# Normalised chunked delta-rule recurrence block with pooling and gated embedding

A Trainium2 kernel in Tile, and a series of changes to it. Each change is traced through the code, then its result is given.

The kernel splits fp32 operands into high and low `F32R` parts and forms the large input and output products from three matmuls each. For each of the `NJ = 8` row groups, `prepare` scales keys and receptances on VectorE, `scores` forms masked score blocks, `invert` solves the 32×32 triangular blocks as a generator of 31 steps, `gather` assembles the inverse and `recur` walks `NCH = 8` chunks of 64 steps. While group `j` is in `recur`, the steps of `invert(j + 1)` and the projection matmuls pulled by `pump` fill the gaps. Scratch tiles in `rw` share tags with one, two or four slots, DRAM tiles carry layout changes, and PE instructions are kept in program order while `pin[0]` is set. Finished rows go to `yd`, are read back by `load_y`, and feed the output projection, the gate and the final norm.

## The inputs

The reference program's inputs, by name, type and shape:

~~~text
x: float32 [1, 512, 2048]
p: float32 [1, 1, 512, 256]
norm_g: float32 [1, 2048]
w_in: float32 [1, 2048, 6272]
mu: float32 [1, 3200]
w0: float32 [1, 1024]
w_up: float32 [1, 64, 1024]
a0: float32 [1, 1024]
a_up: float32 [1, 64, 1024]
v0: float32 [0, 1024]
v_down: float32 [0, 1024, 32]
v_up: float32 [0, 32, 1024]
k_k: float32 [1, 1024]
k_a: float32 [1, 1024]
r_k: float32 [1, 16, 64]
ln_w: float32 [1, 1024]
ln_b: float32 [1, 1024]
w_pool: float32 [1, 4, 256, 256]
pool_scale: float32 [1, 1024]
w_out: float32 [1, 2048, 2048]
w_ple: float32 [1, 256, 2048]
w_pg: float32 [1, 2048, 2048]
b_pg: float32 [1, 2048]
final_g: float32 [2048]
~~~

## The kernel

This version passes the check below. Parts that the changes do not touch are left out, as marked.

~~~python
import math
from contextlib import ExitStack
import concourse.bass as bass
import concourse.tile as tile
from concourse import mybir
from concourse.masks import make_identity
from concourse._compat import with_exitstack
F32 = mybir.dt.float32
F32R = mybir.dt.float32r
I32 = mybir.dt.int32
AF = mybir.ActivationFunctionType
ALU = mybir.AluOpType
P = 128
T = 512
D = 2048
KT = D // P
NT = T // P
DR = 1024
NJ = DR // P
LORA = 64
C = 64
NCH = T // C
DPLE = 256
WINDOWS = (2, 4, 8, 16)
O_R, O_K, O_V, O_L, O_G = 0, DR, 2 * DR, 3 * DR, 3 * DR + 128
O_U, O_GP = O_G + DR, O_G + 2 * DR
KAPPA = math.exp(-0.5)
CK = 4
@with_exitstack
def trunk_kernel(ctx: ExitStack, tc: tile.TileContext, x, p, norm_g, w_in, mu, w0, w_up, a0, a_up,
                 k_k, k_a, r_k, ln_w, ln_b, w_pool, pool_scale, w_out, w_ple, w_pg, b_pg, final_g, out):
    nc = tc.nc
    PSUM = bass.MemoryType.PSUM
    x, p, w_in, w_out, w_ple, w_pg = x[0], p[0, 0], w_in[0], w_out[0], w_ple[0], w_pg[0]
    out = out[0]
    cst = ctx.enter_context(tc.tile_pool(name="cst", bufs=1))
    dram = ctx.enter_context(tc.tile_pool(name="dram", bufs=2, space=bass.MemoryType.DRAM))
    wp = ctx.enter_context(tc.tile_pool(name="wp", bufs=4))
    hp = ctx.enter_context(tc.tile_pool(name="hp", bufs=1))
    s2 = ctx.enter_context(ExitStack())
    psA = s2.enter_context(tc.tile_pool(name="psA", bufs=2, space=PSUM))
    psM = s2.enter_context(tc.tile_pool(name="psM", bufs=3, space=PSUM))
    sx = ctx.enter_context(ExitStack())
    xp = sx.enter_context(tc.tile_pool(name="xp", bufs=4))
    psX = sx.enter_context(tc.tile_pool(name="psX", bufs=3, space=PSUM))
    xs = []
    def load_x(tt, parts):
        xt = xp.tile([P, D], F32, name=f"xt{tt}", tag="xt")
        w_ = D // parts
        for i in range(parts):
            nc.sync.dma_start(out=xt[:, i * w_:(i + 1) * w_], in_=x[tt * P:(tt + 1) * P, i * w_:(i + 1) * w_])
        xs.append(xt)
    load_x(0, 4)
    ngr = xp.tile([KT, P], F32, name="ngr", bufs=1)
    nc.sync.dma_start(out=ngr, in_=norm_g[0].rearrange("(r c) -> r c", c=P))
    load_x(1, 4)
    epsr = cst.tile([P, 1], F32, name="epsr")
    nc.gpsimd.memset(epsr, 1e-6)
    warm = cst.tile([P, 1], F32, name="warm")
    nc.scalar.activation(warm, epsr, AF.Sqrt)
    ident = cst.tile([P, P], F32, name="ident")
    make_identity(nc, ident)
    def keep_if(ap, pattern, cmp, base, mult, fill=0.0):
        nc.gpsimd.affine_select(out=ap, in_=ap, pattern=pattern, compare_op=cmp, fill=fill,
                                base=base, channel_multiplier=mult)
    blkf = xp.tile([P, P], F32, name="blkf", bufs=1)
# ... lines 67 to 69 left out
    blk = cst.tile([P, P], F32R, name="blk")
    nc.vector.tensor_copy(blk, blkf)
    seg = cst.tile([P, T], F32, name="seg")
    nc.gpsimd.memset(seg, 1.0)
    nc.gpsimd.memset(seg.rearrange("p (c t) -> p c t", t=C)[:, :, 0:1], 0.0)
    msk = cst.tile([P, 3, C], F32, name="msk")
# ... lines 76 to 80 left out
    i32 = cst.tile([P, 8, 32], F32, name="i32")
# ... lines 82 to 92 left out
    prow = xp.tile([nr, P], F32, name="prow", bufs=1)
    prm = cst.tile([P, nr], F32, name="prm")
    ngc = cst.tile([P, KT], F32, name="ngc")
    dprm = cst.tile([P, 25 + 9 * 8], F32, name="dprm")
    def pc(n_, i):
        return prm[:, col[n_] + i:col[n_] + i + 1]
    def dp(o, i):
        return dprm[:, o + i:o + i + 1]
    hhi = hp.tile([P, KT, T], F32R, name="hhi", tag="ahi")
    hlo = hp.tile([P, KT, T], F32R, name="hlo", tag="alo")
    def wsplit(src, kt, n, nm):
        raw = wp.tile([P, kt, n], F32, name=f"raw_{nm}", tag="raw")
        nc.sync.dma_start(out=raw, in_=src)
        hi = wp.tile([P, kt, n], F32R, name=f"whi_{nm}", tag="whi")
        lo = wp.tile([P, kt, n], F32R, name=f"wlo_{nm}", tag="wlo")
        nc.scalar.copy(hi, raw)
        nc.vector.tensor_tensor(lo, raw, hi.bitcast(F32), ALU.subtract)
        return hi, lo
    def split(hi, lo, src):
        c_ = nc.scalar.copy(hi, src)
        nc.vector.tensor_tensor(lo, src, hi.bitcast(F32), ALU.subtract)
        return c_
    def rsqrt(y, v, t):
        nc.vector.tensor_scalar(y.bitcast(I32), v.bitcast(I32), -0.5, float(0x5F3759DF), ALU.mult, ALU.add)
        nc.vector.tensor_scalar(v, v, -0.5, None, ALU.mult)
        for _ in range(3):
            if v.shape[-1] * v.shape[1] == 1:
                nc.vector.scalar_tensor_tensor(t, y, v, y, ALU.mult, ALU.mult)
            else:
                nc.vector.tensor_tensor(t, y, v, ALU.mult)
                nc.vector.tensor_tensor(t, t, y, ALU.mult)
            nc.vector.scalar_tensor_tensor(y, t, 1.5, y, ALU.add, ALU.mult)
    pin = [False]
    def mm(*a, **k):
        i = nc.tensor.matmul(*a, **k)
        return tc.keep_in_program_order(i) if pin[0] else i
    def tr(*a):
        i = nc.tensor.transpose(*a)
        return tc.keep_in_program_order(i) if pin[0] else i
    def mm3(ps, wh, wl, xh, xl, first, last):
        mm(ps, wh, xh, start=first, stop=False)
        mm(ps, wh, xl, start=False, stop=False)
        return mm(ps, wl, xh, start=False, stop=last)
    plan, ready = [], {}
    def plan_cols(c0, nm):
        for c in range(KT // CK):
            plan.append((nm, c, w_in[c * CK * P:(c + 1) * CK * P, c0:c0 + P].rearrange("(k p) n -> p k n", p=P), CK, P))
    def chunk(nm, c, ahead=2):
        while (nm, c) not in ready or ahead > 0:
            if (nm, c) in ready:
                ahead -= 1
            if not plan:
                break
            n_, c_, src, kt, w_ = plan.pop(0)
            if (n_, c_) not in ready:
                ready[n_, c_] = wsplit(src, kt, w_, f"{n_}_{c_}")
        return ready.pop((nm, c))
    yd = dram.tile([KT, P, T], F32, name="yd", bufs=1)
    LORD = (2, "l", "l", "l", "l", 3)
# ... lines 152 to 154 left out
    EC = 512
# ... lines 156 to 164 left out
    pled = dram.tile([T, D], F32, name="pled", bufs=1)
# ... lines 166 to 185 left out
    def load_l():
        n_, c_, src, kt, w_ = plan.pop(0)
        raw = wp.tile([P, kt, w_], F32, name=f"raw_{n_}_{c_}", tag="raw")
        nc.sync.dma_start(out=raw, in_=src)
        lraw.append(raw)
# ... lines 191 to 198 left out
    WPOS, SPOS = (5, 7, 9, 11), (5, 10)
    def stats(tt, parts=2):
        w_ = D // parts
        ss = xp.tile([P, parts], F32, name=f"ss{tt}", tag="ss")
        for i in range(parts):
            cs = slice(i * w_, (i + 1) * w_)
            junk = xp.tile([P, w_], F32, name=f"junk{tt}_{i}", tag=f"junk{i % 2}", bufs=2)
# ... lines 206 to 210 left out
        rs = xp.tile([P, 1], F32, name=f"rs{tt}", tag="rs")
# ... lines 212 to 221 left out
    pt = psM.tile([P, T], F32, name="pt_prm", tag="m")
# ... lines 223 to 225 left out
    zl = psA.tile([P, T], F32, name="zl", tag="acc")
    def half(hf):
        return slice(256 * hf, 256 * hf + 256)
    def xt_half(hf, d):
        hc = half(hf)
        pt = (psM, psX)[d % 2].tile([P, T], F32, name=f"pt_h{hf}_{d}", tag="mx"[d % 2])
        for i in range(2):
            src = xs[2 * hf + i][:, d * P:(d + 1) * P]
            nc.tensor.transpose(pt[:, i * P:(i + 1) * P], src, ident)
        nc.scalar.activation(hhi[:, d, hc], pt[:, 0:256], AF.Copy, scale=ngc[:, d:d + 1])
        nc.vector.scalar_tensor_tensor(hlo[:, d, hc], pt[:, 0:256], ngc[:, d:d + 1], hhi[:, d, hc].bitcast(F32),
                                       ALU.mult, ALU.subtract)
    def z_half(hf, d):
        hc = half(hf)
        wh, wl = wl_[d // CK]
        mm3(zl[:, hc], wh[:, d % CK, :], wl[:, d % CK, :], hhi[:, d, hc], hlo[:, d, hc], d == 0, d == KT - 1)
    wl_ = []
    for d in range(KT):
        xt_half(0, d)
        if d in WPOS:
            c = len(wl_)
            wh = wp.tile([P, CK, P], F32R, name=f"whi_l_{c}", tag="whi")
            wl = wp.tile([P, CK, P], F32R, name=f"wlo_l_{c}", tag="wlo")
# ... lines 249 to 257 left out
    pt = psM.tile([P, T], F32, name="pt_prm", tag="m")
# ... lines 259 to 262 left out
    for g, win in enumerate(WINDOWS):
        t_ = cst.tile([P, win], F32, name=f"rc{g}")
# ... lines 265 to 267 left out
    def derived(o, n_, cnt, m_, a_):
        nc.vector.tensor_scalar(dprm[:, o:o + cnt], prm[:, col[n_]:col[n_] + cnt], m_, a_, ALU.mult, ALU.add)
# ... lines 270 to 280 left out
    pp = spp.enter_context(tc.tile_pool(name="pp", bufs=2))
    s2a = ctx.enter_context(ExitStack())
    rw = s2a.enter_context(tc.tile_pool(name="rw", bufs=1))
    psS = s2a.enter_context(tc.tile_pool(name="psS", bufs=1, space=PSUM))
    psY = s2a.enter_context(tc.tile_pool(name="psY", bufs=2, space=PSUM))
    pin[0] = True
    wab = {}
    def load_ab(j):
        jc = slice(j * P, (j + 1) * P)
        w2 = []
        for nm, src in (("u", w_up), ("a", a_up)):
            raw = rw.tile([P, P], F32, name=f"{nm}r{j}", tag=f"l{nm}r")
            for h in range(2):
                nc.scalar.dma_start(out=raw[64 * h:64 * h + 64, :], in_=src[0, :, jc])
            w2.append((raw, rw.tile([P, P], F32R, name=f"{nm}s{j}", tag=f"l{nm}s")))
        wab[j] = w2
    load_ab(0)
    sbd = [rw.tile([P, P], F32, name=f"sbd{i}") for i in range(2)]
    zsp = [rw.tile([P, P], F32, name=f"zs{i}") for i in range(2)]
    uaz = [rw.tile([P, P], F32R, name=f"uaz{i}") for i in range(2)]
# ... lines 301 to 304 left out
    def shifted(ps, dst, mi):
        nc.scalar.activation(dst, ps, AF.Copy, scale=dp(0, mi))
        nc.vector.scalar_tensor_tensor(dst[:, 1:T], ps[:, 0:T - 1], pc("mu", mi), dst[:, 1:T], ALU.mult, ALU.add)
    def silu2(ps, dst):
        nc.scalar.activation(dst, ps, AF.Tanh, scale=0.5)
        nc.vector.scalar_tensor_tensor(dst, dst, 1.0, ps, ALU.add, ALU.mult)
    la = rw.tile([P, T], F32, name="la", tag="t", bufs=4)
    shifted(zl, la, 24)
    nc.scalar.activation(la[0:64, :], la[0:64, :], AF.Tanh)
    lal = rw.tile([P, T], F32R, name="lal")
    hh = []
    for nm, rows in (("u", slice(0, 64)), ("a", slice(64, 128))):
        dup = rw.tile([P, T], F32, name=f"dup_{nm}", tag="t", bufs=4)
        for h in range(2):
            nc.scalar.dma_start(out=dup[64 * h:64 * h + 64, :], in_=la[rows, :])
        t_ = rw.tile([P, T], F32R, name=f"{nm}hh")
# ... lines 321 to 326 left out
    def zcols(ps, nm):
        for c in range(KT // CK):
            wh, wl = chunk(nm, c)
            for k in range(CK):
                kk = c * CK + k
                mm3(ps, wh[:, k, :], wl[:, k, :], hhi[:, kk, :], hlo[:, kk, :], kk == 0, kk == KT - 1)
                place[0] = 3 * (kk + 1)
                yield 3
    def pool_unit(n):
        g, i = n // 4, n % 2
        win = WINDOWS[g]
        ps = psA.tile([P, T], F32, name=f"zb{n}", tag="acc")
        yield from zcols(ps, f"b{n}")
        if n % 4 < 2:
            u_ = pp.tile([P, T], F32, name=f"u{n}", tag="u")
# ... lines 342 to 344 left out
            while w_ < win:
                n_ = pp.tile([P, T], F32, name=f"sw{n}_{w_}", tag="sw")
# ... lines 347 to 351 left out
            if i == 0:
                dhl[g] = (pp.tile([P, 2, T], F32R, name=f"dh{g}", tag="dh", bufs=1),
                          pp.tile([P, 2, T], F32R, name=f"dl{g}", tag="dl", bufs=1))
# ... lines 355 to 358 left out
        sgp = pp.tile([P, T], F32, name=f"sgp{n}", tag="sgp", bufs=1)
        silu2(ps, sgp)
        pq = psM.tile([P, T], F32, name=f"pp{n}", tag="m")
# ... lines 362 to 369 left out
    def embed_unit(ec):
        ws = [chunk(f"e{ec}_{k}", 0) for k in range(2)]
        for tt in range(NT):
            ts_ = slice(tt * P, (tt + 1) * P)
            pq = (psA, psM)[tt % 2].tile([P, EC], F32, name=f"pple{ec}_{tt}", tag=("acc", "m")[tt % 2])
# ... lines 375 to 382 left out
            t_ = pp.tile([P, EC], F32, name=f"ple{ec}_{tt}", tag=("u", "sw")[tt % 2])
# ... lines 384 to 386 left out
    def stream():
        for kind, nm, j in jobs:
# ... lines 389 to 394 left out
            if kind == "p":
                for k in range(2):
                    pt = psM.tile([P, T], F32, name=f"ppt{k}", tag="m")
                    for tt in range(NT):
                        tr(pt[:, tt * P:(tt + 1) * P], pn[0][:, tt, k * P:(k + 1) * P], ident)
                    a_ = rw.tile([P, T], F32R, name=f"phi{k}", tag=("sk", "sr")[k], bufs=2)
                    b_ = rw.tile([P, T], F32R, name=f"plo{k}", tag=("sv", "sg")[k], bufs=2)
# ... lines 402 to 405 left out
            ps = psA.tile([P, T], F32, name=f"z{nm}{j}", tag="acc")
            yield from zcols(ps, f"{nm}{j}")
            t_ = rw.tile([P, T], F32, name=f"s{nm}{j}", tag=f"s{nm}", bufs=2)
# ... lines 409 to 415 left out
    def pump(n):
        debt[0] += n
        while debt[0] > 0:
            c = next(big, None)
            if c is None:
                debt[0] = 0
                return
            debt[0] -= c
    def pump_to(n):
        debt[0] += n
        unit, half = sum(HC), HC[2]
        off = (place[0] + debt[0]) % unit
        debt[0] += min((-off, half - off, unit - off), key=abs)
        pump(0)
    def need(nm, j):
        while (nm, j) not in zt:
            if next(big, None) is None:
                assert (nm, j) in zt
        return zt[nm, j]
    pws, kks, late = {}, {}, [None]
    H1, H2, H3, H4, H5, HE = 6, 12, 20, 8, 13, 40
    def decay_and_rate(j):
        (ur, us), (ar_, as_) = wab.pop(j)
        for raw, st, z_, lo, hi in ((ur, us, uaz[0], slice(64, 128), slice(0, 64)),
                                    (ar_, as_, uaz[1], slice(0, 64), slice(64, 128))):
            nc.scalar.copy(st, raw)
            nc.scalar.copy(z_[hi, :], raw[hi, :])
            nc.vector.tensor_tensor(st[lo, :], raw[lo, :], st[lo, :].bitcast(F32), ALU.subtract)
        ps = psM.tile([P, T], F32, name=f"pu{j}", tag="m")
        mm(ps, us, uhh, start=True, stop=False)
        mm(ps, uaz[0], lal, start=False, stop=True)
        sig = rw.tile([P, T], F32, name=f"sig{j}", tag="t", bufs=4)
        nc.scalar.activation(sig, ps, AF.Tanh, scale=0.5, bias=dp(81, j))
        nc.vector.tensor_scalar(sig, sig, 0.5, 0.5, ALU.mult, ALU.add)
        nc.vector.tensor_tensor_scan(sig, seg, sig, 0.0, ALU.mult, ALU.add)
        pw = rw.tile([P, NCH, C + 1], F32, name=f"pw{j}", tag="pw", bufs=2)
        ipw = rw.tile([P, NCH, C], F32, name=f"ipw{j}", tag="ipw")
        nc.gpsimd.memset(pw[:, :, 0:1], 1.0)
        sig3 = sig.rearrange("p (c t) -> p c t", t=C)
        nc.scalar.activation(pw[:, :, 1:C + 1], sig3, AF.Exp, scale=-KAPPA)
        nc.scalar.activation(ipw, sig3, AF.Exp, scale=KAPPA)
        ps = psM.tile([P, T], F32, name=f"pa{j}", tag="m")
        mm(ps, as_, ahh, start=True, stop=False)
        mm(ps, uaz[1], lal, start=False, stop=True)
        tha = rw.tile([P, T], F32, name=f"tha{j}", tag="tha")
        nc.scalar.activation(tha, ps, AF.Tanh, scale=0.5, bias=dp(25, j))
        pws[j] = (pw, ipw, tha)
    st_ = {}
    def prepare_key(j):
        k_ = need("k", j)
        kk = rw.tile([P, T], F32, name=f"kk{j}", tag="kk")
        nc.scalar.activation(kk, k_, AF.Square, scale=pc("k_k", j))
        kqh = rw.tile([P, T], F32R, name=f"kqh{j}", tag="t", bufs=4)
        kql = rw.tile([P, T], F32R, name=f"kql{j}", tag="t", bufs=4)
        split(kqh, kql, kk)
        kks[j] = (kk, kqh, kql)
    def norm_key(j):
        kk, kqh, kql = kks[j]
        ps = psM.tile([P, T], F32, name=f"pss{j}", tag="m")
        mm(ps, blk, kqh, start=True, stop=False)
        mm(ps, blk, kql, start=False, stop=True)
        late[0] = nc.vector.tensor_scalar(kk, ps, 1e-24, None, ALU.max)
    def scale_key(j):
        k_, kk = need("k", j), kks[j][0]
        nc.vector.reciprocal(kk, kk)
        nc.vector.scalar_tensor_tensor(kk, k_, pc("k_k", j), kk, ALU.mult, ALU.mult)
        kks[j] = kk
    def prepare(j):
        k_, r_, v_ = need("k", j), need("r", j), need("v", j)
        pw, ipw, tha = pws.pop(j)
        kk = kks.pop(j)
        if j + 1 < NJ:
            load_ab(j + 1)
        ar = rw.tile([P, NCH // 2, 4, C], F32, name=f"ar{j}", tag="ar", bufs=2)
        bk = rw.tile([P, NCH // 2, 4, C], F32, name=f"bk{j}", tag="bk")
        k4 = kk.rearrange("p (q c t) -> p q c t", c=2, t=C)
        pw4 = pw.rearrange("p (q c) t -> p q c t", c=2)
        i4 = ipw.rearrange("p (q c) t -> p q c t", c=2)
        kp = rw.tile([P, T], F32, name=f"kp{j}", tag="kp")
        nc.vector.tensor_scalar(kp, tha, dp(33, j), dp(41, j), ALU.mult, ALU.add)
        nc.vector.tensor_tensor(kp, kp, k_, ALU.mult)
        nc.vector.tensor_scalar(tha, tha, 0.5, 0.5, ALU.mult, ALU.add)
        nc.vector.tensor_tensor(ar[:, :, 0::3, :], r_.rearrange("p (q c t) -> p q c t", c=2, t=C),
                                pw4[:, :, :, 1:C + 1], ALU.mult)
        nc.vector.tensor_tensor(bk[:, :, 0::3, :], kp.rearrange("p (q c t) -> p q c t", c=2, t=C), i4, ALU.mult)
        nc.vector.scalar_tensor_tensor(ar[:, :, 1:3, :], k_.rearrange("p (q c t) -> p q c t", c=2, t=C), dp(89, j),
                                       pw4[:, :, :, 0:C], ALU.mult, ALU.mult)
        nc.vector.tensor_tensor(kk, kk, tha, ALU.mult)
        made = nc.vector.tensor_tensor(bk[:, :, 1:3, :], k4, i4, ALU.mult)
        with tc.issue_after(made.ins):
            nc.vector.scalar_tensor_tensor(kp, r_, dp(49, j), kp, ALU.mult, ALU.mult)
            if gates:
                gates.pop()()
        kph = rw.tile([P, T], F32R, name=f"kph{j}", tag="t", bufs=4)
        kpl = rw.tile([P, T], F32R, name=f"kpl{j}", tag="t", bufs=4)
        split(kph, kpl, kp)
        bkd = dram.tile([P, NCH * P], F32, name=f"bkd{j}", tag="bkd")
        nc.sync.dma_start(out=bkd, in_=bk.rearrange("p q s c -> p (q s c)"))
        st_[j] = dict(pw=pw, ar=ar, bk=bk, bkd=bkd, v_=v_, kp=(kph, kpl))
    bkn = rw.tile([P, NCH, P], F32, name="bkn")
    def turn_key(j, hf):
        cs = slice(4 * hf, 4 * hf + 4)
        nc.vector.transpose(bkn[:, cs, :].rearrange("p c (b k) -> p (c b) k", k=32),
                            st_[j]["bg"][:, cs, :, :].rearrange("p c b k -> p (c b) k"))
    def scores(j):
        ar, bk, v_ = (st_[j][n_] for n_ in ("ar", "bk", "v_"))
        kph, kpl = st_[j].pop("kp")
        mt = rw.tile([P, 2, 8, 2, C], F32, name=f"mt{j}", tag="mt", bufs=2)
        pm = [[psM.tile([P, T], F32, name=f"pm{j}_{par}0", tag="m"),
               psY.tile([P, T], F32, name=f"pm{j}_{par}1", tag="y")] for par in range(2)]
        for par in range(2):
            for q in range(4):
                for h in range(2):
                    rows = slice(64 * h, 64 * h + 64)
                    mm(pm[par][h][:, q * P:(q + 1) * P], bk[rows, q, 2 * par:2 * par + 2, :],
                       ar[rows, q, 2 * par:2 * par + 2, :], start=True, stop=True)
        for par in range(2):
            for h in range(2):
                nc.vector.tensor_tensor(mt[:, par, h::2, :, :],
                                        pm[par][h].rearrange("p (u a t) -> p u a t", u=4, a=2),
                                        msk[:, par:par + 2, :].unsqueeze(1).to_broadcast([P, 4, 2, C]), ALU.mult)
        ps = psM.tile([P, T], F32, name=f"pbo{j}", tag="m")
        mm(ps, blk, kph, start=True, stop=False)
        mm(ps, blk, kpl, start=False, stop=True)
        bv = rw.tile([P, T], F32, name=f"bv{j}", tag="bv", bufs=2)
        nc.vector.tensor_tensor(bv, ps, v_, ALU.mult)
        nd = dram.tile([2, 2, 8, 32, 32], F32, name=f"nd{j}", tag="nd")
# ... lines 543 to 549 left out
        for i in range(2):
            t_ = rw.tile([P, 16, 32], F32, name=f"n32{j}_{i}", tag=("kk", "kp")[i])
            n_ = nc.sync.dma_start(out=t_, in_=nd[:, :, :, 16 * i:16 * i + 16, :].rearrange(
                "a b u r c -> (a b u) r c").unsqueeze(0).to_broadcast([4, 32, 16, 32]))
            nb.append(t_)
        bg = rw.tile([P, NCH, 4, 32], F32, name=f"bg{j}", tag="bk")
        with tc.issue_after(n_.ins):
            for q in range(4):
                nc.sync.dma_start(out=bg[32 * q:32 * q + 32],
                                  in_=st_[j]["bkd"].rearrange("(b k) (c q i) -> q k c b i", b=4, q=4, i=32)[q])
        st_[j].update(mt=mt, nb=nb, bv=bv, bg=bg)
    def invert(j):
        nb = st_[j].pop("nb")
        xw = rw.tile([P, 8, 32], F32, name=f"xw{j}", tag="xw")
        tm = rw.tile([P, 8, 32], F32, name=f"tm{j}", tag="tm")
        for s in range(31):
            n_, w_ = s // 4 + 1, 31 - s
            xin = i32 if s == 0 else xw
            nc.vector.tensor_tensor(tm[:, 0:n_, 0:w_], xin[:, 0:n_, s:s + 1].to_broadcast([P, n_, w_]),
                                    nb[s // 16][:, s % 16:s % 16 + 1, s + 1:32].to_broadcast([P, n_, w_]), ALU.mult)
            if s == 0:
                nc.gpsimd.tensor_copy(xw, i32)
            nc.vector.tensor_tensor(xw[:, 0:n_, s + 1:32], xw[:, 0:n_, s + 1:32], tm[:, 0:n_, 0:w_], ALU.add)
            yield
        xd = dram.tile([2, 2, 8, 8, 4, 32], F32, name=f"xd{j}", tag="xd")
        for q in range(4):
            nc.sync.dma_start(out=xd[:, :, :, :, q, :].rearrange("a b u i c -> (a b u) i c"),
                              in_=xw[32 * q:32 * q + 32])
        x1 = rw.tile([P, 8, C], F32, name=f"x1{j}", tag="x1", bufs=2)
        nc.gpsimd.memset(x1, 0.0)
        for par in range(2):
            pb = 64 * (1 - par)
            for b in range(2):
                nc.sync.dma_start(out=x1[pb + 32 * b:pb + 32 * b + 32, :, 32 * b:32 * b + 32],
                                  in_=xd[par, b].rearrange("u i q c -> (i q) u c"))
        st_[j]["x1"] = x1
    def gather(j):
        d = st_[j]
        v_, mt = d.pop("v_"), d["mt"]
        if j + 1 < NJ:
            prepare_key(j + 1)
            decay_and_rate(j + 1)
        uv = rw.tile([P, NCH, P], F32, name=f"uv{j}", tag="uv")
        ps = psY.tile([P, T], F32, name=f"pv{j}", tag="y")
        for tt in range(NT):
            tr(ps[:, tt * P:(tt + 1) * P], v_[:, tt * P:(tt + 1) * P], ident)
        pv = ps.rearrange("p (t c) -> p t c", c=P)
        nc.scalar.copy(uv[0:64, 0::2, :], pv[0:64])
        nc.scalar.copy(uv[64:128, 1::2, :], pv[64:128])
        if j == 0:
            turn_key(0, 0)
            turn_key(0, 1)
        pump(H4)
        d.update(uv=uv)
        if j + 1 < NJ:
            norm_key(j + 1)
        pump(H5)
        pump(HX)
        x1 = d["x1"]
        def units(fn):
            for u in range(8):
                for par in range(2):
                    fn(u, par, 64 * (1 - par))
        y1 = rw.tile([P, 8, 32], F32, name=f"y1{j}", tag="tm")
        with tc.issue_after(late[0].ins):
            yt = [nc.vector.transpose(y1[pb:pb + 32], x1[pb:pb + 32, :, 0:32]) for pb in (0, 64)]
        with tc.issue_after(yt[0].ins), tc.issue_after(yt[1].ins):
            end = normed.pop()() if normed else yt[1]
        if j + 1 < NJ:
            with tc.issue_after(yt[0].ins), tc.issue_after(end.ins):
                scale_key(j + 1)
        ps3 = psM.tile([P, 8, 32], F32, name=f"pq2{j}", tag="m")
        units(lambda u, par, pb: mm(ps3[pb + 32:pb + 64, u, :],
                                                  mt[pb:pb + 32, par, u, 1 - par, 32:64],
                                                  y1[pb:pb + 32, u, :], start=True, stop=True,
                                                  tile_position=(pb, pb + 32)))
        q2t = rw.tile([P, 8, 32], F32, name=f"q2{j}", tag="xw")
        with tc.high_priority(offset=HP):
            for pb in (0, 64):
                nc.scalar.copy(q2t[pb + 32:pb + 64], ps3[pb + 32:pb + 64])
        psv = psM.tile([P, 8, C], F32, name=f"pmv{j}", tag="m")
        units(lambda u, par, pb: mm(psv[pb:pb + 64, u, :], mt[64 - pb:128 - pb, par, u, 1 - par, :],
                                    uv[64 - pb:128 - pb, 2 * (u // 2) + par, 64 * (u % 2):64 * (u % 2) + 64],
                                    start=True, stop=True))
        ps4 = psM.tile([P, 8, 32], F32, name=f"px2{j}", tag="m")
        units(lambda u, par, pb: mm(ps4[pb:pb + 32, u, :], q2t[pb + 32:pb + 64, u, :],
                                                  x1[pb + 32:pb + 64, u, 32:64], start=True, stop=True,
                                                  tile_position=(pb + 32, pb)))
        for pb in (0, 64):
            nc.scalar.copy(x1[pb:pb + 32, :, 32:64], ps4[pb:pb + 32])
        mv = rw.tile([P, 4, P], F32, name=f"mv{j}", tag="mv")
        nc.scalar.copy(zsp[0][64:128, :].rearrange("p (h t) -> p h t", h=2), psv[64:128, 0:2, :])
        nc.scalar.copy(mv.rearrange("p q (h t) -> p (q h) t", h=2), psv)
        d["mv"] = mv
        pump(H1)
        if pending:
            gates.append(pending.pop()())
        pump(H1)
    def recur(j, work, between):
        d = st_.pop(j)
        pw, ar, mt, bv, uv, mv, x1 = (d[n_] for n_ in ("pw", "ar", "mt", "bv", "uv", "mv", "x1"))
        hop = [0]
        HC1, HC2, HC3 = HC
        lead = [None]
        def step():
            hop[0] += 1
            if hop[0] > HS:
                with tc.issue_after(lead[0].ins):
                    for _ in range(HN):
                        next(work, None)
        ysb = rw.tile([P, NT, P], F32, name=f"ysb{j}", tag="t", bufs=4)
        pys = {}
        for ch in range(NCH):
            par, q = ch % 2, ch // 2
            pb = 64 * (1 - par)
            cur, nxt = sbd[ch % 2], sbd[(ch + 1) % 2]
            pcc = pw[:, ch, C:C + 1]
            sl = slice((ch % 4) * P, (ch % 4 + 1) * P)
            if ch % 4 == 0:
                pys[ch // 4] = psY.tile([P, T], F32, name=f"py{j}_{ch}", tag="y")
            py = pys[ch // 4]
            zs = zsp[par]
            if ch > 0:
                mm(py[:, sl], ar[:, q, 2 * par:2 * par + 2, :], cur, start=ch in (1, 4), stop=True,
                                 skip_group_check=True)
                with tc.high_priority(offset=HP):
                    lead[0] = nc.vector.tensor_tensor(zs[pb:pb + 64], py[pb:pb + 64, sl], mv[pb:pb + 64, q, :],
                                                      ALU.add)
                step()
                pump(HC1)
            if ch == NCH - 1 and j + 1 < NJ:
                with tc.issue_after(lead[0].ins):
                    turn_key(j + 1, 0)
                    turn_key(j + 1, 1)
            psu = psS.tile([P, T], F32, name=f"pu{j}_{ch}", tag="s")
            mm(psu[:, 0:P], x1[:, 2 * q:2 * q + 2, :], zs, start=True, stop=True)
            for h in range(2):
                hc = slice(64 * h, 64 * h + 64)
                with tc.high_priority(offset=HP):
                    nc.scalar.copy(uv[pb:pb + 64, ch, hc], psu[hc, hc])
            step()
            pump(HC2)
            if ch < NCH - 1:
                pss = psS.tile([P, T], F32, name=f"ps{j}_{ch}", tag="s")
                mm(pss[:, 0:P], bkn[:, ch, :], uv[:, ch, :], start=True, stop=True)
                for h in range(2):
                    hc = slice(64 * h, 64 * h + 64)
                    with tc.high_priority(offset=HP):
                        if ch == 0:
                            lead[0] = nc.vector.tensor_scalar(nxt[hc, hc], pss[hc, hc], pcc[hc], None, ALU.mult)
                        else:
                            lead[0] = nc.vector.scalar_tensor_tensor(nxt[hc, hc], pss[hc, hc], pcc[hc], s0p[hc, :],
                                                                     ALU.mult, ALU.add)
                s0p = rw.tile([P, C], F32, name=f"s0p{j}_{ch}", tag="s0p", bufs=2)
                pcn = pw[:, ch + 1, C:C + 1]
                if ch < NCH - 2:
                    for h in range(2):
                        hc = slice(64 * h, 64 * h + 64)
                        nc.gpsimd.tensor_scalar(s0p[hc, :], nxt[hc, hc], pcn[hc], None, ALU.mult)
            if ch == NCH - 1:
                for c0 in range(0, NCH, 4):
                    py = pys[c0 // 4]
# ... lines 712 to 720 left out
                    for pr in range(2):
                        yr = slice(64 * pr, 64 * pr + 64)
                        nc.scalar.copy(ysb[yr, c0 // 2:c0 // 2 + 2, :], py4[yr, pr::2, :])
            step()
            if ch == 0:
                between()
            else:
                pump(HC3)
        for _ in work:
            pass
        st = rw.tile([P, 8, 6], F32, name=f"st{j}", tag="st")
        mvr = rw.tile([P, 8, 2], F32, name=f"mvr{j}", tag="mvr")
        y8 = ysb.rearrange("p q (h c) -> p (q h) c", h=2)
        for i in range(8):
            nc.vector.bn_stats(st[:, i, :], y8[:, i, :])
        for i in range(8):
            nc.vector.bn_aggr(mvr[:, i, :], st[:, i, :])
        rs8 = rw.tile([P, 8, 1], F32, name=f"rs8{j}", tag="rs8")
        ve8 = rw.tile([P, 8, 1], F32, name=f"ve8{j}", tag="ve8")
        nc.vector.tensor_scalar(ve8, mvr[:, :, 1:2], 64e-5, None, ALU.add)
        nt8 = rw.tile([P, 8, 1], F32, name=f"nt8{j}", tag="nt8")
        rsqrt(rs8, ve8, nt8)
        def scale():
            for i in range(8):
                last = nc.vector.tensor_scalar(y8[:, i, :], y8[:, i, :], mvr[:, i, 0:1], rs8[:, i, :],
                                               ALU.subtract, ALU.mult)
            return last
        if j + 1 < NJ:
            normed.append(scale)
        else:
            scale()
        def finish():
            sg = need("g", j)
            ps = psM.tile([P, T], F32, name=f"pyt{j}", tag="m")
            for tt in range(NT):
                tr(ps[:, tt * P:(tt + 1) * P], ysb[:, tt, :], ident)
            yo = rw.tile([P, T], F32, name=f"yo{j}", tag="t", bufs=4)
            nc.scalar.activation(yo, ps, AF.Identity, scale=dp(57, j), bias=dp(65, j))
            def gate_out():
                nc.vector.tensor_tensor(yo, yo, bv, ALU.add)
                nc.vector.tensor_tensor(yo, yo, sg, ALU.mult)
                nc.scalar.dma_start(out=yd[j], in_=yo)
            return gate_out
        pending.append(finish)
    HC, HT, HX = (6, 9, 9), 130, 13
    HS, HN = 5, 2
    HP = 1000
    pending, normed, gates = [], [], []
    need("k", 0)
    need("r", 0)
    prepare_key(0)
    decay_and_rate(0)
    norm_key(0)
    scale_key(0)
    prepare(0)
    pump(H3)
# ... lines 777 to 782 left out
    for j in range(NJ):
        def between():
            pump(H3 if j + 1 < NJ else HC[2])
            if j + 1 < NJ:
                scores(j + 1)
                pump_to(H2)
        if j + 1 == NJ:
            pn.append(rw.tile([P, NT, DPLE], F32, name="pn", tag="ar", bufs=2))
            for h in range(2):
                nc.scalar.dma_start(out=pn[0][:, 2 * h:2 * h + 2, :],
                                    in_=p[256 * h:256 * h + 256, :].rearrange("(t p) q -> p t q", p=P))
        if j + 1 < NJ:
            prepare(j + 1)
        elif gates:
            gates.pop()()
        recur(j, invert(j + 1) if j + 1 < NJ else iter(()), between)
        if j + 1 < NJ:
            gather(j + 1)
    pump(HE)
    pending.pop()()()
    s2a.close()
    psB = ctx.enter_context(tc.tile_pool(name="psB", bufs=3, space=PSUM))
    lp = ctx.enter_context(tc.tile_pool(name="lp", bufs=1))
    sy = ctx.enter_context(ExitStack())
    ymp = sy.enter_context(tc.tile_pool(name="ymp", bufs=1))
    yhi = ymp.tile([P, KT, T], F32R, name="yhi")
    ylo = ymp.tile([P, KT, T], F32R, name="ylo")
    AHEAD = 6
    def load_y(k):
        t_ = ymp.tile([P, T], F32, name=f"yin{k}", tag="yin", bufs=AHEAD)
        nc.scalar.dma_start(out=t_, in_=yd[k])
        split(yhi[:, k, :], ylo[:, k, :], t_)
    for k in order[:AHEAD]:
# ... lines 816 to 818 left out
    x2hi = hp.tile([P, KT, T], F32R, name="x2hi", tag="ahi")
    x2lo = hp.tile([P, KT, T], F32R, name="x2lo", tag="alo")
    x2d = dram.tile([T, D], F32, name="x2d", bufs=1)
    KEEP, LATE = 8, 4
    TP = 40
    nacc = [0]
    def acc_tile(nm):
        nacc[0] += 1
        pool, tag = (psB, "accb") if nacc[0] % 5 in (1, 2, 3) else (psA, "acc")
        return pool.tile([P, EC], F32, name=nm, tag=tag)
    def proj(w, hi_, lo_, ec, nm, ks=range(KT), tts=range(NT), keep=None, aside=None):
        acc = {tt: acc_tile(f"acc_{nm}{ec}_{tt}") for tt in tts}
        for i, k in enumerate(ks):
            src = w[k * P:(k + 1) * P, ec * EC:(ec + 1) * EC].unsqueeze(1)
            if nm == "o" and ec == 0 and i + AHEAD < KT:
                load_y(ks[i + AHEAD])
            if (f"{nm}{ec}_{k}", 0) in ready:
# ... lines 836 to 840 left out
            else:
                raw = wp.tile([P, 1, EC], F32, name=f"raw_{nm}{ec}_{k}", tag="raw")
                nc.sync.dma_start(out=raw, in_=src)
                if i < 2:
                    if i == 0:
                        two = [pp.tile([P, 2, EC], F32R, name=f"{g}k", tag=g, bufs=1) for g in ("dh", "dl")]
                    wh, wl = (g[:, i:i + 1, :] for g in two)
                else:
                    own = i < KT - 4
                    wh, wl = ((kp_ if own else wp).tile([P, 1, EC], F32R, name=f"{g}k{k}",
# ... lines 851 to 866 left out
    def recall(ec, pool):
        ples[ec] = []
        for tt in range(NT):
            t_ = pool.tile([P, EC], F32, name=f"pler{ec}_{tt}", tag="ple", bufs=4)
            nc.scalar.dma_start(out=t_, in_=pled[tt * P:(tt + 1) * P, ec * EC:(ec + 1) * EC])
            ples[ec].append(t_)
    for ec in range(D // EC):
# ... lines 874 to 876 left out
        for tt in range(NT):
            rows = slice(tt * P, (tt + 1) * P)
            t_ = pp.tile([P, EC], F32, name=f"x2_{ec}_{tt}", tag=("u", "sw")[tt // 2])
# ... lines 880 to 883 left out
        def turn(ec=ec, x2=x2):
            for i in range(EC // P):
                pt = psM.tile([P, T], F32, name=f"px2_{ec}_{i}", tag="m")
                for tt in range(NT):
                    nc.tensor.transpose(pt[:, tt * P:(tt + 1) * P], x2[tt][:, i * P:(i + 1) * P], ident)
                hi = split(x2hi[:, 4 * ec + i, :], x2lo[:, 4 * ec + i, :], pt)
            return hi
# ... lines 891 to 893 left out
    with tc.tile_pool(name="fp", bufs=2) as fp, tc.tile_pool(name="kp_", bufs=1) as kp_:
        x3 = [fp.tile([P, D], F32, name=f"x3_{tt}", bufs=1) for tt in range(NT)]
        ssq = [fp.tile([P, D // EC + 1], F32, name=f"ssq{tt}", bufs=1) for tt in range(NT)]
        LAST = D // EC - 1
        WIDE, ENDS = 256, 6
        kept = {}
        def vectors(ec):
            es = slice(ec * EC, (ec + 1) * EC)
            bB = fp.tile([P, EC], F32, name=f"bB{ec}", tag="bB")
            nc.scalar.dma_start(out=bB, in_=b_pg[0:1, es].to_broadcast([P, EC]))
            gB = fp.tile([P, EC], F32, name=f"gB{ec}", tag="gB")
            nc.scalar.dma_start(out=gB, in_=final_g[es].unsqueeze(0).to_broadcast([P, EC]))
            return bB, gB
        sq = [None]
        def behind(i, of):
            tc.add_manual_dep(i.ins, of.ins.name, mybir.DependencyInfo(mybir.DependencyClass.NoSync,
                                                                       mybir.DependencyReason.DATA))
        def gate(acc, ec, tt, cs, part, begun=None):
# ... lines 912 to 918 left out
            else:
                all_ = (lp if ec == LAST else fp).tile([P, EC], F32, name=f"gt{ec}_{tt}", **(
# ... lines 921 to 939 left out
        def mean(tt, parts):
            rs = fp.tile([P, 1], F32, name=f"frs{tt}", tag="frs")
            nc.vector.tensor_reduce(rs, ssq[tt][:, 0:parts], mybir.AxisListType.X, ALU.add)
            nc.vector.tensor_scalar(rs, rs, 1.0 / D, 1e-6, ALU.mult, ALU.add)
            return rs
        def root(tt, rs):
            if tt < NT - 1:
                sq[0] = nc.scalar.activation(rs, rs, AF.Sqrt)
            else:
                nc.scalar.activation(rs, ssq[tt][:, LAST + 1:LAST + 2], AF.Sqrt, bias=rs, scale=1.0 / D)
            if tt < NT - 1:
                with tc.issue_after(sq[0].ins):
                    nc.scalar.activation(warm, epsr, AF.Tanh)
            nc.vector.reciprocal(rs, rs)
            return rs
# ... lines 955 to 970 left out
        def fetch(ec, tt):
            x2_ = fp.tile([P, EC], F32, name=f"x2r{ec}_{tt}", tag="x2r", bufs=4)
            nc.scalar.dma_start(out=x2_, in_=x2d[tt * P:(tt + 1) * P, ec * EC:(ec + 1) * EC])
            pre[tt] = (x2_, ple[tt])
# ... lines 975 to 992 left out
        for tt in range(NT):
            ts_ = slice(tt * P, (tt + 1) * P)
            def products(a_, ks, hc, first=False, last=True):
                for k in ks:
                    wh, wl = kept[k]
                    mm3(a_, x2hi[:, k, ts_], x2lo[:, k, ts_], wh[:, 0, hc], wl[:, 0, hc], first and k == ks[0],
                        last and k == ks[-1])
# ... lines 1000 to 1023 left out
_INS = ["x", "p", "norm_g", "w_in", "mu", "w0", "w_up", "a0", "a_up", "k_k", "k_a", "r_k", "ln_w", "ln_b",
        "w_pool", "pool_scale", "w_out", "w_ple", "w_pg", "b_pg", "final_g"]
def kernel(**inputs):
# ... lines 1027 to 1031 left out
    for name in _INS:
        a = _np.ascontiguousarray(inputs[name])
        arrays[f"in_{name}_dram"] = a
        args.append(nc.dram_tensor(f"in_{name}_dram", a.shape, mybir.dt.from_np(a.dtype), kind="ExternalInput").ap())
    args.append(nc.dram_tensor("out_dram", (1, T, D), F32, kind="ExternalOutput").ap())
# ... lines 1037 to 1041 left out
~~~

## The check

Each version is built for the chip and then run in the instruction-level simulator with its race detector on. The run must end, and the outputs must be finite and agree with the reference within bounds. A version can fail by a data race (a PSUM bank conflict among them), a semaphore race, a deadlock, NaN or inf, wrong values, a read of memory that it has not written, or a refusal by the build. The simulator fills memory that was never written with NaN and refuses most reads of bytes that still belong to an earlier tile. Tile gives a tile its slot at its first write; tiles of one tag take their slots in the order in which the code first writes them, while other ready work may be reordered; a deadlock over slots is found when the kernel is built.

## Change 1, to the kernel above

~~~diff
--- before.py
+++ after.py
@@ -432,7 +432,7 @@
             if next(big, None) is None:
                 assert (nm, j) in zt
         return zt[nm, j]
-    pws, kks, late = {}, {}, [None]
+    pws, kks, nrs = {}, {}, {}
     H1, H2, H3, H4, H5, HE = 6, 12, 20, 8, 13, 40
     def decay_and_rate(j):
         (ur, us), (ar_, as_) = wab.pop(j)
@@ -474,10 +474,21 @@
         ps = psM.tile([P, T], F32, name=f"pss{j}", tag="m")
         mm(ps, blk, kqh, start=True, stop=False)
         mm(ps, blk, kql, start=False, stop=True)
-        late[0] = nc.vector.tensor_scalar(kk, ps, 1e-24, None, ALU.max)
+        nc.scalar.copy(kk, ps)
+        nrd = dram.tile([2, T], F32, name=f"nrd{j}", tag="nrd")
+        nc.sync.dma_start(out=nrd, in_=kk[0::64, :])
+        nr = rw.tile([P, 8], F32, name=f"nr{j}", tag="nr")
+        nc.sync.dma_start(out=nr, in_=nrd.rearrange("h (p e) -> (h p) e", e=8))
+        nrs[j] = nr
     def scale_key(j):
         k_, kk = need("k", j), kks[j][0]
-        nc.vector.reciprocal(kk, kk)
+        nr = nrs.pop(j)
+        nc.vector.tensor_scalar(nr, nr, 1e-24, None, ALU.max)
+        nc.vector.reciprocal(nr, nr)
+        ird = dram.tile([2, T], F32, name=f"ird{j}", tag="ird")
+        nc.sync.dma_start(out=ird.rearrange("h (p e) -> (h p) e", e=8), in_=nr)
+        for h in range(2):
+            nc.sync.dma_start(out=kk[64 * h:64 * h + 64], in_=ird[h:h + 1].to_broadcast([64, T]))
         nc.vector.scalar_tensor_tensor(kk, k_, pc("k_k", j), kk, ALU.mult, ALU.mult)
         kks[j] = kk
     def prepare(j):
@@ -611,8 +622,7 @@
                 for par in range(2):
                     fn(u, par, 64 * (1 - par))
         y1 = rw.tile([P, 8, 32], F32, name=f"y1{j}", tag="tm")
-        with tc.issue_after(late[0].ins):
-            yt = [nc.vector.transpose(y1[pb:pb + 32], x1[pb:pb + 32, :, 0:32]) for pb in (0, 64)]
+        yt = [nc.vector.transpose(y1[pb:pb + 32], x1[pb:pb + 32, :, 0:32]) for pb in (0, 64)]
         with tc.issue_after(yt[0].ins), tc.issue_after(yt[1].ins):
             end = normed.pop()() if normed else yt[1]
         if j + 1 < NJ:
@@ -793,8 +803,6 @@
                                     in_=p[256 * h:256 * h + 256, :].rearrange("(t p) q -> p t q", p=P))
         if j + 1 < NJ:
             prepare(j + 1)
-        elif gates:
-            gates.pop()()
         recur(j, invert(j + 1) if j + 1 < NJ else iter(()), between)
         if j + 1 < NJ:
             gather(j + 1)
~~~

The change takes the reciprocal of the key norms on a compact `nr` tile, reached and left through the DRAM tiles `nrd` and `ird`, and edits the ordering around `yt` and the main loop's `gates` branch. Two things are to be checked: whether the broadcast from `ird` returns each head's inverse norms to its own rows of `kk`, and whether every `gate_out` put in `gates` is called.

`kk[0::64, :]` takes rows 0 and 64, one from each 64-row head, and fills `nrd` with 2×512 values. With `e=8` each head gives 64 rows of `nr`, so `nr[64 * h + p, e]` is time step `8 * p + e` of head `h`. `ird` is written through the same rearrangement, and `ird[h:h + 1]` is repeated over rows `64 * h` to `64 * h + 63` of `kk`. Each head receives its own inverse norms.

`gather(j + 1)` calls `finish` of group `j` and appends the returned `gate_out` to `gates`; the only printed call of an entry of `gates` is now `gates.pop()()` in `prepare`. `gather(6)` appends the one for group 5 and `prepare(7)` calls it. `gather(7)` then appends the one for group 6. At `j = 7` the test `j + 1 < NJ` is false, `prepare` is skipped, and the `elif gates:` branch is gone. `pending.pop()()()` handles group 7 only. The store to `yd[6]` is never issued, so `load_y(6)` reads a [128, 512] block of DRAM that was never written, which the simulator holds as NaN.

Verdict: it produces NaN or inf.

Result: the version produced NaN or inf.

~~~text
NonfiniteError: yd_136 has 65536 nan elements, 100%
~~~

## Change 2, to the kernel above

~~~diff
--- before.py
+++ after.py
@@ -432,7 +432,7 @@
             if next(big, None) is None:
                 assert (nm, j) in zt
         return zt[nm, j]
-    pws, kks, late = {}, {}, [None]
+    pws, kks, nrs = {}, {}, {}
     H1, H2, H3, H4, H5, HE = 6, 12, 20, 8, 13, 40
     def decay_and_rate(j):
         (ur, us), (ar_, as_) = wab.pop(j)
@@ -474,10 +474,26 @@
         ps = psM.tile([P, T], F32, name=f"pss{j}", tag="m")
         mm(ps, blk, kqh, start=True, stop=False)
         mm(ps, blk, kql, start=False, stop=True)
-        late[0] = nc.vector.tensor_scalar(kk, ps, 1e-24, None, ALU.max)
+        if j == 0:
+            nc.vector.tensor_scalar(kk, ps, 1e-24, None, ALU.max)
+            nc.vector.reciprocal(kk, kk)
+            return
+        nc.scalar.copy(kk, ps)
+        nrd = dram.tile([2, T], F32, name=f"nrd{j}", tag="nrd")
+        nc.sync.dma_start(out=nrd, in_=kk[0::64, :])
+        nr = rw.tile([P, 8], F32, name=f"nr{j}", tag="nr")
+        nc.sync.dma_start(out=nr, in_=nrd.rearrange("h (p e) -> (h p) e", e=8))
+        nrs[j] = nr
+    def spread_norm(j):
+        nr, kk = nrs.pop(j), kks[j][0]
+        nc.vector.tensor_scalar(nr, nr, 1e-24, None, ALU.max)
+        nc.vector.reciprocal(nr, nr)
+        ird = dram.tile([2, T], F32, name=f"ird{j}", tag="ird")
+        nc.sync.dma_start(out=ird.rearrange("h (p e) -> (h p) e", e=8), in_=nr)
+        for h in range(2):
+            nc.sync.dma_start(out=kk[64 * h:64 * h + 64], in_=ird[h:h + 1].to_broadcast([64, T]))
     def scale_key(j):
         k_, kk = need("k", j), kks[j][0]
-        nc.vector.reciprocal(kk, kk)
         nc.vector.scalar_tensor_tensor(kk, k_, pc("k_k", j), kk, ALU.mult, ALU.mult)
         kks[j] = kk
     def prepare(j):
@@ -611,12 +627,11 @@
                 for par in range(2):
                     fn(u, par, 64 * (1 - par))
         y1 = rw.tile([P, 8, 32], F32, name=f"y1{j}", tag="tm")
-        with tc.issue_after(late[0].ins):
-            yt = [nc.vector.transpose(y1[pb:pb + 32], x1[pb:pb + 32, :, 0:32]) for pb in (0, 64)]
+        yt = [nc.vector.transpose(y1[pb:pb + 32], x1[pb:pb + 32, :, 0:32]) for pb in (0, 64)]
         with tc.issue_after(yt[0].ins), tc.issue_after(yt[1].ins):
-            end = normed.pop()() if normed else yt[1]
-        if j + 1 < NJ:
-            with tc.issue_after(yt[0].ins), tc.issue_after(end.ins):
+            if normed:
+                normed.pop()()
+            if j + 1 < NJ:
                 scale_key(j + 1)
         ps3 = psM.tile([P, 8, 32], F32, name=f"pq2{j}", tag="m")
         units(lambda u, par, pb: mm(ps3[pb + 32:pb + 64, u, :],
~~~

The change keeps the direct reciprocal for the first key, sends later key norms through `nrd` to a compact `nr`, defines `spread_norm` to invert and broadcast them, and drops the `late` ordering. Two things are to be checked: whether `kk[0::64, :]` and the `nrd` rearrangement carry one norm per head and time step, and whether `kk` holds the inverse norms whenever `scale_key` reads it.

`kk[0::64, :]` selects rows 0 and 64, one per 64-row head, with 512 time steps each. `nrd.rearrange("h (p e) -> (h p) e", e=8)` lays these 1024 values over 128 rows of 8, so `nr` holds one norm per head and step.

For every key after the first, the clamp, the reciprocal and the DMAs back into `kk` stand only in `spread_norm`. The diff adds no call of it, and the kernel it edits has no such name. `norm_key(0)` inverts `kk` itself. For `j = 1` it ends with `nc.scalar.copy(kk, ps)` and the trip to `nr`, and `scale_key(1)` no longer holds a reciprocal. It multiplies the key by the sum of squares S instead of by 1/S, so `kk` carries an extra factor S².

`prepare(1)` carries this into `bk[:, :, 1:3, :]`, `scores(1)` into the score blocks, and `invert(1)` multiplies a column of `xw` by a row of `nb` at each of its steps after the first. Every further step can add another S² factor to the product, and the products written to `tm` in `invert(1)` leave the range of fp32.

Verdict: it produces NaN or inf.

Result: the version produced NaN or inf.

~~~text
NonfiniteError: tm1_1870 has 734 nonfinite elements, 19.773706896551722%
~~~

## Change 3, to the kernel above

~~~diff
--- before.py
+++ after.py
@@ -432,7 +432,7 @@
             if next(big, None) is None:
                 assert (nm, j) in zt
         return zt[nm, j]
-    pws, kks, late = {}, {}, [None]
+    pws, kks, nrs, read = {}, {}, {}, []
     H1, H2, H3, H4, H5, HE = 6, 12, 20, 8, 13, 40
     def decay_and_rate(j):
         (ur, us), (ar_, as_) = wab.pop(j)
@@ -474,10 +474,26 @@
         ps = psM.tile([P, T], F32, name=f"pss{j}", tag="m")
         mm(ps, blk, kqh, start=True, stop=False)
         mm(ps, blk, kql, start=False, stop=True)
-        late[0] = nc.vector.tensor_scalar(kk, ps, 1e-24, None, ALU.max)
+        if j == 0:
+            nc.vector.tensor_scalar(kk, ps, 1e-24, None, ALU.max)
+            nc.vector.reciprocal(kk, kk)
+            return
+        nc.scalar.copy(kk, ps)
+        nrd = dram.tile([2, T], F32, name=f"nrd{j}", tag="nrd")
+        nc.sync.dma_start(out=nrd, in_=kk[0::64, :])
+        nr = rw.tile([P, 8], F32, name=f"nr{j}", tag="nr")
+        nc.sync.dma_start(out=nr, in_=nrd.rearrange("h (p e) -> (h p) e", e=8))
+        nrs[j] = nr
+    def spread_norm(j):
+        nr, kk = nrs.pop(j), kks[j][0]
+        nc.vector.tensor_scalar(nr, nr, 1e-24, None, ALU.max)
+        nc.vector.reciprocal(nr, nr)
+        ird = dram.tile([2, T], F32, name=f"ird{j}", tag="ird")
+        nc.sync.dma_start(out=ird.rearrange("h (p e) -> (h p) e", e=8), in_=nr)
+        for h in range(2):
+            nc.sync.dma_start(out=kk[64 * h:64 * h + 64], in_=ird[h:h + 1].to_broadcast([64, T]))
     def scale_key(j):
         k_, kk = need("k", j), kks[j][0]
-        nc.vector.reciprocal(kk, kk)
         nc.vector.scalar_tensor_tensor(kk, k_, pc("k_k", j), kk, ALU.mult, ALU.mult)
         kks[j] = kk
     def prepare(j):
@@ -580,14 +596,15 @@
         for par in range(2):
             pb = 64 * (1 - par)
             for b in range(2):
-                nc.sync.dma_start(out=x1[pb + 32 * b:pb + 32 * b + 32, :, 32 * b:32 * b + 32],
-                                  in_=xd[par, b].rearrange("u i q c -> (i q) u c"))
+                read.append(nc.sync.dma_start(out=x1[pb + 32 * b:pb + 32 * b + 32, :, 32 * b:32 * b + 32],
+                                              in_=xd[par, b].rearrange("u i q c -> (i q) u c")))
         st_[j]["x1"] = x1
     def gather(j):
         d = st_[j]
         v_, mt = d.pop("v_"), d["mt"]
         if j + 1 < NJ:
-            prepare_key(j + 1)
+            if j == 0:
+                prepare_key(1)
             decay_and_rate(j + 1)
         uv = rw.tile([P, NCH, P], F32, name=f"uv{j}", tag="uv")
         ps = psY.tile([P, T], F32, name=f"pv{j}", tag="y")
@@ -601,8 +618,11 @@
             turn_key(0, 1)
         pump(H4)
         d.update(uv=uv)
+        if j == 0:
+            norm_key(1)
         if j + 1 < NJ:
-            norm_key(j + 1)
+            with tc.issue_after(read[-1].ins):
+                spread_norm(j + 1)
         pump(H5)
         pump(HX)
         x1 = d["x1"]
@@ -611,8 +631,7 @@
                 for par in range(2):
                     fn(u, par, 64 * (1 - par))
         y1 = rw.tile([P, 8, 32], F32, name=f"y1{j}", tag="tm")
-        with tc.issue_after(late[0].ins):
-            yt = [nc.vector.transpose(y1[pb:pb + 32], x1[pb:pb + 32, :, 0:32]) for pb in (0, 64)]
+        yt = [nc.vector.transpose(y1[pb:pb + 32], x1[pb:pb + 32, :, 0:32]) for pb in (0, 64)]
         with tc.issue_after(yt[0].ins), tc.issue_after(yt[1].ins):
             end = normed.pop()() if normed else yt[1]
         if j + 1 < NJ:
@@ -689,6 +708,8 @@
                     nc.scalar.copy(uv[pb:pb + 64, ch, hc], psu[hc, hc])
             step()
             pump(HC2)
+            if j + 2 < NJ and ch == 5:
+                norm_key(j + 2)
             if ch < NCH - 1:
                 pss = psS.tile([P, T], F32, name=f"ps{j}_{ch}", tag="s")
                 mm(pss[:, 0:P], bkn[:, ch, :], uv[:, ch, :], start=True, stop=True)
@@ -722,6 +743,8 @@
                         yr = slice(64 * pr, 64 * pr + 64)
                         nc.scalar.copy(ysb[yr, c0 // 2:c0 // 2 + 2, :], py4[yr, pr::2, :])
             step()
+            if j + 2 < NJ and ch == 4:
+                prepare_key(j + 2)
             if ch == 0:
                 between()
             else:
~~~

The change inverts key norms on a compact `nr` via DRAM and moves `prepare_key` and `norm_key` for later keys into the preceding `recur`, with `spread_norm` in `gather`. Two things are to be checked: whether `invert` has issued its last read of `nb[0]` before `prepare_key(j + 2)` claims the `kk` slot, and whether `spread_norm` finds the right `nr` and a valid `read[-1]`.

`nb[0]` holds tag `kk`, which has one slot, and `invert` reads it for `s` = 0 to 15. `step` pulls `HN = 2` iterations once `hop[0]` exceeds `HS = 5`. Chunk 0 has two `step` calls and later chunks three, so chunk 1 ends at hop 5 and chunk 4 at hop 14. Hops 6 to 14 pull 18 iterations, `s` = 0 to 17. `prepare_key(j + 2)` follows the last `step` of chunk 4, two iterations after the final read of `nb[0]`, so the new `kk` waits only on earlier work. Its `kqh` and `kql` are read by `norm_key(j + 2)` at chunk 5, before `ysb` is written at chunk 7.

`gather(0)` runs `norm_key(1)` just before `spread_norm(1)`. `gather(j + 1)` pops `nrs[j + 2]`, filled in `recur(j)`, up to key 7 from `recur(5)`; the single `nr` slot is free because each `spread_norm` precedes the next `norm_key`. `read[-1]` is valid: `invert` appends four DMAs before it sets `"x1"`, which `gather` needs. The edge puts only the `ird` DMAs behind the last of those loads, and the loads need none of them.

Verdict: it passes the check.

Result: the version passed the check.

## Change 4, to the kernel above

~~~diff
--- before.py
+++ after.py
@@ -432,7 +432,7 @@
             if next(big, None) is None:
                 assert (nm, j) in zt
         return zt[nm, j]
-    pws, kks, late = {}, {}, [None]
+    pws, kks, nrs = {}, {}, {}
     H1, H2, H3, H4, H5, HE = 6, 12, 20, 8, 13, 40
     def decay_and_rate(j):
         (ur, us), (ar_, as_) = wab.pop(j)
@@ -474,10 +474,21 @@
         ps = psM.tile([P, T], F32, name=f"pss{j}", tag="m")
         mm(ps, blk, kqh, start=True, stop=False)
         mm(ps, blk, kql, start=False, stop=True)
-        late[0] = nc.vector.tensor_scalar(kk, ps, 1e-24, None, ALU.max)
+        nc.scalar.copy(kk, ps)
+        nrd = dram.tile([2, T], F32, name=f"nrd{j}", tag="nrd")
+        nc.sync.dma_start(out=nrd, in_=kk[0::64, :])
+        nr = rw.tile([P, 8], F32, name=f"nr{j}", tag="nr")
+        nc.sync.dma_start(out=nr, in_=nrd.rearrange("h (p e) -> (h p) e", e=8))
+        nrs[j] = nr
     def scale_key(j):
         k_, kk = need("k", j), kks[j][0]
-        nc.vector.reciprocal(kk, kk)
+        nr = nrs.pop(j)
+        nc.vector.tensor_scalar(nr, nr, 1e-24, None, ALU.max)
+        nc.vector.reciprocal(nr, nr)
+        ird = dram.tile([2, T], F32, name=f"ird{j}", tag="ird")
+        nc.sync.dma_start(out=ird.rearrange("h (p e) -> (h p) e", e=8), in_=nr)
+        for h in range(2):
+            nc.sync.dma_start(out=kk[64 * h:64 * h + 64], in_=ird[h:h + 1].to_broadcast([64, T]))
         nc.vector.scalar_tensor_tensor(kk, k_, pc("k_k", j), kk, ALU.mult, ALU.mult)
         kks[j] = kk
     def prepare(j):
@@ -611,12 +622,11 @@
                 for par in range(2):
                     fn(u, par, 64 * (1 - par))
         y1 = rw.tile([P, 8, 32], F32, name=f"y1{j}", tag="tm")
-        with tc.issue_after(late[0].ins):
-            yt = [nc.vector.transpose(y1[pb:pb + 32], x1[pb:pb + 32, :, 0:32]) for pb in (0, 64)]
+        yt = [nc.vector.transpose(y1[pb:pb + 32], x1[pb:pb + 32, :, 0:32]) for pb in (0, 64)]
         with tc.issue_after(yt[0].ins), tc.issue_after(yt[1].ins):
-            end = normed.pop()() if normed else yt[1]
-        if j + 1 < NJ:
-            with tc.issue_after(yt[0].ins), tc.issue_after(end.ins):
+            if normed:
+                normed.pop()()
+            if j + 1 < NJ:
                 scale_key(j + 1)
         ps3 = psM.tile([P, 8, 32], F32, name=f"pq2{j}", tag="m")
         units(lambda u, par, pb: mm(ps3[pb + 32:pb + 64, u, :],
~~~

The change moves the key norms through `nrd` into a compact `nr`, inverts them there inside `scale_key`, broadcasts them back into `kk` through `ird`, and relaxes the ordering around `yt`. Two things are to be checked: whether the two rearrangements and the broadcast return each inverse norm to its own head and time step, and whether the added DMAs and `issue_after` edges leave a schedule free of cycles.

Rows 0 and 64 of `kk` go to `nrd` as 2×512 values. With `e=8`, row `64 * h + p` of `nr` holds steps `8 * p` to `8 * p + 7` of head `h`. The inverse is stored to `ird` through the identical rearrangement, so `ird[h, t]` belongs to head `h`, step `t`, and it is repeated over that head's 64 rows of `kk`. The Trainium skill's page on DMA says a DMA that reads what an earlier one wrote needs that one's completion semaphore; `nrd`, `nr` and `ird` are tracked tiles, so those waits are generated.

The dependencies run one way: `nc.scalar.copy(kk, ps)`, `nrd`, `nr`, clamp and reciprocal, `ird`, `kk`, final multiply. `nr` has one slot, and its last reader, the DMA to `ird`, stands in `scale_key(j)`, before `norm_key(j + 1)` refills it. The `issue_after` blocks put only VectorE instructions behind the two `yt` transposes. Those read `x1`, which `invert(j)` has loaded, and need neither `kk` nor `nr`. The postponed scaling writes `ysb` alone, reads it with `mvr` and `rs8`, and shares no operand with `scale_key`. No edge leads back.

Verdict: it passes the check.

Result: the version passed the check.
